# A change to a kernel

A Trainium2 kernel in raw Bass. Each change is traced through the code before it is run; then its result is given, and at the end why.

## The inputs

From the reference program:

~~~python
D_MODEL = 2048
BATCH = 1
SEQ = 1024
DEPTH = 1
D_MIX = D_MODEL
D_CONV = D_MIX // 2
CONV_GROUPS = 8
CONV_WIDTH = 31
D_SSD = D_MIX - D_CONV
SSD_HEAD_DIM = 64
SSD_HEADS = D_SSD // SSD_HEAD_DIM
SSD_GROUPS = 2
SSD_STATE = 128
SSD_CONV_WIDTH = 4
SSD_CHUNK = 128
SSD_XBC = D_SSD + 2 * SSD_GROUPS * SSD_STATE
D_IN_TOTAL = 2 * D_CONV + D_SSD + SSD_XBC + SSD_HEADS
N_EXPERTS = 32
N_EXPERT_GROUPS = 8
EXPERTS_PER_GROUP = N_EXPERTS // N_EXPERT_GROUPS
TOP_K = 2
D_EXPERT = 512
MOE_BLOCK = 128
EPS = 1e-6
kernel_name = "hymba_conformer_ssd_grouped_moe_adaln"
_drawn_inputs = setup_inputs
def setup_inputs(seed: int = 0) -> dict:
    key = jax.random.key(seed)
    ks = jax.random.split(key, 26)
    f32 = jnp.float32
    n = lambda k, s, sc: jax.random.normal(k, s, f32) * sc
    gn = SSD_GROUPS * SSD_STATE
    dt0 = jnp.exp(jax.random.uniform(ks[13], (DEPTH, SSD_HEADS), f32)
                  * (np.log(0.1) - np.log(1e-3)) + np.log(1e-3))
    return {
        "x": n(ks[0], (BATCH, SEQ, D_MODEL), 1.0),
        "c": n(ks[1], (BATCH, D_MODEL), 1.0),
        "w_mod": n(ks[2], (DEPTH, D_MODEL, 6 * D_MODEL), 0.5 * D_MODEL ** -0.5),
        "b_mod": n(ks[3], (DEPTH, 6 * D_MODEL), 0.02),
        "norm1_w": 1.0 + n(ks[4], (DEPTH, D_MODEL), 0.02),
        "w_in": n(ks[5], (DEPTH, D_MODEL, D_IN_TOTAL), D_MODEL ** -0.5),
        "conv_dw_w": n(ks[6], (DEPTH, CONV_WIDTH, D_CONV), CONV_WIDTH ** -0.5),
        "conv_dw_b": n(ks[7], (DEPTH, D_CONV), 0.02),
        "conv_ln_w": 1.0 + n(ks[8], (DEPTH, D_CONV), 0.02),
        "conv_ln_b": n(ks[9], (DEPTH, D_CONV), 0.02),
        "ssd_conv_w": n(ks[10], (DEPTH, SSD_CONV_WIDTH, SSD_XBC), SSD_CONV_WIDTH ** -0.5),
        "ssd_conv_b": n(ks[11], (DEPTH, SSD_XBC), 0.02),
        "a_log": jnp.log(jax.random.uniform(ks[12], (DEPTH, SSD_HEADS), f32, 1.0, 16.0)),
        "dt_bias": dt0 + jnp.log(-jnp.expm1(-dt0)),
        "d_skip": 1.0 + n(ks[14], (DEPTH, SSD_HEADS), 0.02),
        "ssd_norm_w": 1.0 + n(ks[15], (DEPTH, D_SSD), 0.02),
        "w_out": n(ks[16], (DEPTH, D_MIX, D_MODEL), D_MIX ** -0.5),
        "norm2_w": 1.0 + n(ks[17], (DEPTH, D_MODEL), 0.02),
        "w_router": n(ks[18], (D_MODEL, N_EXPERTS), D_MODEL ** -0.5),
        "router_bias": n(ks[19], (N_EXPERTS,), 0.01),
        "w_gate": n(ks[20], (DEPTH, N_EXPERTS, D_MODEL, D_EXPERT), D_MODEL ** -0.5),
        "w_up": n(ks[21], (DEPTH, N_EXPERTS, D_MODEL, D_EXPERT), D_MODEL ** -0.5),
        "w_down": n(ks[22], (DEPTH, N_EXPERTS, D_EXPERT, D_MODEL), D_EXPERT ** -0.5),
        "final_norm_w": 1.0 + n(ks[23], (D_MODEL,), 0.02),
    }
def setup_inputs(seed=0):
    import zlib
    import numpy as np
    out = dict(_drawn_inputs(seed))
    spreads = {}
    factors = {'norm1_w': 3.723,
     'conv_dw_b': 13.842,
     'conv_ln_w': 21.635,
     'conv_ln_b': 23.286,
     'ssd_conv_b': 10.229,
     'd_skip': 51.264,
     'ssd_norm_w': 18.681,
     'final_norm_w': 8.13,
     'norm2_w': 4.422}
    for name, (base, spread) in spreads.items():
        noise = np.random.default_rng([zlib.crc32(name.encode()), seed]).standard_normal(out[name].shape)
        drawn = base * np.exp(spread * noise) if base else spread * noise
        out[name] = __import__('jax').numpy.asarray(drawn.astype(out[name].dtype))
    for name, factor in factors.items():
        out[name] = (out[name] * factor).astype(out[name].dtype)
    return out
~~~

## The kernel

This version passes the check below. Parts that the changes do not touch are left out, as marked.

~~~python
from contextlib import ExitStack
import numpy as np
import concourse.bass as bass
from concourse import mybir
F32 = mybir.dt.float32
U32 = mybir.dt.uint32
I32 = mybir.dt.int32
F32R = mybir.dt.float32r
ALU = mybir.AluOpType
ACT = mybir.ActivationFunctionType
X = mybir.AxisListType.X
ds = bass.ds
P = 128
D = 2048
KT = D // P
SEQ = 1024
# ... lines 17 to 20 left out
TAPS = 31
STAPS = 4
XBC = DS + 4 * P
XT = XBC // P
H = 16
HD = 64
# ... lines 27 to 35 left out
V_TAP, V_CB, V_LNW, V_LNB, V_STAP, V_SB, V_SNW, V_D, NV = 0, 31, 32, 33, 34, 38, 39, 40, 41
class Order:
    def __init__(self, eng, sem, base=0):
        self.eng, self.sem, self.base, self.n = eng, sem, base, 0
    def __call__(self, ins):
        self.n += 1
        ins.then_inc(self.sem, 1)
        self.eng.wait_ge(self.sem, self.base + self.n)
def hybrid_layer(nc, x, c, w_mod, b_mod, norm1_w, w_in, conv_dw_w, conv_dw_b, conv_ln_w, conv_ln_b,
# ... lines 45 to 53 left out
    xbc_d = scratch("xbc_d", (XT, P, SEQ))
    modp_d = scratch("modp_d", (2, P, 1024))
# ... lines 56 to 64 left out
    def sem(name):
        assert name not in sems
# ... lines 67 to 78 left out
    with top:
        ps = top.enter_context(nc.psum_tensor("ps", [P, 8 * 512], F32))
        ident = sb(top, "ident", [P, P])
        ones = sb(top, "ones", [P, P])
# ... lines 83 to 86 left out
        vecs = sb(top, "vecs", [P, XT, NV])
# ... lines 88 to 100 left out
        with ExitStack() as st:
# ... lines 102 to 124 left out
            with nc.Block() as block:
                @block.gpsimd
                def _(pool):
                    pool.memset(vrow[:], 0.0).then_inc(s_vz, 1)
                    pool.memset(ident[:], 0.0).then_inc(s_const, 1)
                    pool.memset(ones[:], 1.0).then_inc(s_const, 1)
# ... lines 131 to 134 left out
                    pool.memset(vecs[:], 0.0).then_inc(s_const, 1)
# ... lines 136 to 143 left out
                def _(sp):
                    with sp.Fori(0, KT // 4) as i:
                        for q in range(4):
                            sp.wait_ge(s_wmfree[q], i)
                            sp.dma_start(wm[:, q, :], wm_v[ds(4 * i + q, 1), :, 0:2 * D].rearrange("a p n -> (a p) n")
                                         ).then_inc(s_wm[q], 16)
                @block.scalar
                def _(act):
# ... lines 152 to 156 left out
                    rows = [(V_TAP, TAPS, DC, conv_dw_w[0]), (V_CB, 1, DC, conv_dw_b), (V_LNW, 1, DC, conv_ln_w),
                            (V_LNB, 1, DC, conv_ln_b), (V_STAP, STAPS, XBC, ssd_conv_w[0]), (V_SB, 1, XBC, ssd_conv_b),
# ... lines 159 to 165 left out
                    with act.Fori(0, TT // 2) as i:
                        for b in range(2):
                            act.wait_ge(s_xn, 2 * i)
                            act.dma_start(xin[:, b, :], x[ds((2 * i + b) * P, P), :]).then_inc(s_x[b], 16)
                        for b in range(2):
                            j = 2 * i + b
                            act.wait_ge(s_x[b], 16 * i + 16)
                            act.activation(junk[:], xin[:, b, :], ACT.Square,
                                           accum_out=ssq[:, ds(j, 1)]).then_inc(s_sqd, 1)
                            act.wait_ge(s_sqd, j + 1)
                            act.activation(std[:, ds(j, 1)], ssq[:, ds(j, 1)], ACT.Sqrt, bias=epsc[:],
                                           scale=1.0 / D).then_inc(s_std, 1)
                            for q in range(4):
                                act.wait_ge(s_xtr, 4 * j + q + 1)
                                act.activation(hT[:, 4 * q:4 * q + 4, ds(j * P, P)],
                                               ps[:, 512 * q:512 * q + 512].rearrange("p (a b) -> p a b", b=P),
                                               ACT.Copy).then_inc(s_xev, 1)
                @block.vector
                def _(dve):
# ... lines 185 to 187 left out
                    with dve.Fori(0, TT // 2) as i:
                        order = Order(dve, o_p0, i * 2)
                        for b in range(2):
                            j = 2 * i + b
                            for q in (2 * b, 2 * b + 1):
                                dve.wait_ge(s_wm[q], 16 * i + 16)
                                dve.scalar_tensor_tensor(out=macc[:], in0=wm[:, q, :], scalar=cact[:, ds(4 * i + q, 1)],
# ... lines 195 to 197 left out
                            order(dve.reciprocal(rstd[:, ds(j, 1)], std[:, ds(j, 1)]))
                            dve.wait_ge(s_xtr, 4 * j)
                            dve.tensor_scalar(xn[:], xin[:, b, :], rstd[:, ds(j, 1)], None, ALU.mult).then_inc(s_xn, 1)
                    order = Order(dve, o_p0, TT)
                    dve.wait_ge(s_vtr, 1)
                    dve.tensor_copy(vecs[:, :, 0:V_D], ps[:, 2560:2560 + XT * V_D].rearrange("p (a b) -> p a b", b=V_D))
                    for r in range(2):
                        dve.tensor_copy(vecs[HD * r:HD * r + HD, 0:CT, V_D],
# ... lines 206 to 212 left out
                def _(pe):
# ... lines 214 to 219 left out
                    with pe.Fori(0, TT) as j:
# ... lines 221 to 227 left out
                            last.then_inc(s_xtr, 1)
                    pe.wait_ge(s_wmfree[3], KT // 4)
                    mv = macc[:].rearrange("p (v m t) -> p v t m", v=2, t=KT)
                    for v in range(2):
                        for t in range(KT):
                            last = pe.matmul(ps[:, 2048 + v * KT + t:2049 + v * KT + t], mv[:, v, t, :],
# ... lines 234 to 240 stand in the diff
            wih = sb(st, "wih", [P, 3, 8, P], F32R)
            wil = sb(st, "wil", [P, 3, 8, P], F32R)
            wm2 = sb(st, "wm2", [P, 2, 1024])
            macc2 = sb(st, "macc2", [P, 1024])
            sg = sb(st, "sg", [P, SEQ])
            u = sb(st, "u", [P, TAPS - 1 + SEQ])
            acc = sb(st, "acc", [P, SEQ])
            dd = sb(st, "dd", [P, SEQ])
            sq = sb(st, "sq", [P, SEQ])
            xpad = sb(st, "xpad", [P, STAPS - 1 + SEQ])
            vcur = sb(st, "vcur", [P, NV])
            vcur3 = sb(st, "vcur3", [P, 3, NV])
            wdh = wih[:, 0, 0:2, :].rearrange("p a (t h) -> p (a t) h", h=H)
            wdl = wil[:, 0, 0:2, :].rearrange("p a (t h) -> p (a t) h", h=H)
# ... lines 255 to 258 left out
            s_w = [sem(f"w_in_loaded{s}") for s in range(3)]
            s_wr, s_wsp = sem("w_in_rounded"), [sem(f"w_in_split{s}") for s in range(3)]
            s_wu = [sem(f"w_in_used{s}") for s in range(3)]
            s_mt, s_mh, s_ml, s_wdr, s_wds = (sem("h_modulated"), sem("h_rounded"), sem("h_split"),
                                              sem("w_dt_rounded"), sem("w_dt_split"))
            mslot = [wm2[:, 0, :], wm2[:, 1, :], sq[:], u[:, TAPS - 1:]]
            s_wm2 = [sem(f"wmod2_loaded{b}") for b in range(4)]
            s_wm2u = [sem(f"wmod2_summed{b}") for b in range(4)]
            s_dtl, s_sig, s_u, s_z, s_conv = (sem("dt_inputs_loaded"), sem("g_sigmoid"), sem("u_ready"),
# ... lines 268 to 270 left out
            s_y, s_zs, s_ys, s_ms = sem("conv_out"), sem("z_stored"), sem("y_stored"), sem("modp_stored")
            s_pad, s_dtc, s_dtt = sem("xbc_padded"), sem("dt_copied"), sem("dt_transposed")
            s_cb, s_xo, s_xs = sem("xbc_conv_done"), sem("xbc_silu"), sem("xbc_stored")
            s_pz, s_dtp, s_dx, s_de, o_p1, o_p1b, o_p1c = (sem("pads_zeroed"), sem("dt_projected"), sem("dt_exp_in"),
                                                    sem("dt_exp_out"), sem("p1a_order"), sem("p1b_order"), sem("p1c_order"))
            wi_v = w_in.rearrange("(p t) n -> p t n", t=KT)
            wm2_v = w_mod.rearrange("(p t) n -> p t n", t=KT)
            with nc.Block() as block:
                @block.sync
                def _(sp):
                    sp.dma_start(dtb[:], bcast(dt_bias, H)).then_inc(s_dtl, 16)
                    sp.dma_start(acol[:], bcast(a_log, H)).then_inc(s_dtl, 16)
                    def load(r, q, col, it):
# ... lines 284 to 286 left out
                        sp.wait_ge(s_wsp[k % 3], 2 * it + k // 3)
                        sp.dma_start(wraw_i[:, k % 3, :, :], wi_v[:, 8 * q:8 * q + 8, ds(col, P)]).then_inc(s_w[k % 3], 16)
                    with sp.Fori(0, NA) as it:
# ... lines 290 to 292 left out
                    for r in range(3):
                        for q in range(2):
                            load(r, q, COL_XBC + r * P, NA)
                    with sp.Fori(1, NB) as it:
                        for r in range(3):
                            for q in range(2):
                                load(r, q, it * (3 * P) + (COL_XBC + r * P), it + NA)
                @block.gpsimd
# ... lines 301 to 315 stand in the diff
                    pool.wait_ge(s_wdr, 1)
                    pool.tensor_tensor(wdl, wdt, wdh.bitcast(F32), ALU.subtract).then_inc(s_wds, 1)
# ... lines 318 to 325 stand in the diff
                            t = 8 * q + k
                            if begin:
                                pe.wait_ge(s_ml, t + 1)
                            for n, (w, x_) in enumerate(((wih, hh), (wih, hl), (wil, hh))):
                                for h in range(2):
                                    last = pe.matmul(ps[:, 1024 * r + 512 * h:1024 * r + 512 * h + 512], w[:, s, k, :],
                                                     x_[:, t, 512 * h:512 * h + 512],
                                                     start=(t == 0 and n == 0), stop=(t == KT - 1 and n == 2))
                        last.then_inc(s_wu[s], 1)
# ... lines 335 to 339 left out
                def pe_mean(pe, n):
                    pe.wait_ge(s_conv, n)
                    pe.wait_ge(s_sd, n - 1)
                    stat(pe, acc, s_mean)
                def pe_var(pe, n):
                    pe.wait_ge(s_sq, n)
                    stat(pe, sq, s_var)
                @block.tensor
# ... lines 348 to 370 stand in the diff
                            proj(pe, r, it + NA)
                    pe.wait_ge(s_wds, 1)
                    pe.wait_ge(s_sd, NA)
                    for h in range(2):
                        for t in range(KT):
                            for n, (w, x_) in enumerate(((wdh, hh), (wdl, hh), (wdh, hl))):
# ... lines 377 to 381 left out
                    pe.wait_ge(s_pad, XT)
                    for j in range(TT):
                        last = pe.transpose(ps[:, j * H:(j + 1) * H], sq[0:H, j * P:(j + 1) * P], ident[0:H, 0:H])
                    last.then_inc(s_dtt, 1)
                def act_square(act, n):
# ... lines 387 to 395 stand in the diff
                    act.wait_ge(s_y, n)
                    act.dma_start(ycv_d[tile, :, :].rearrange("a p n -> (a p) n"), sq[:]).then_inc(s_ys, 16)
                def act_gates(act, it):
                    tile_done(act, 0, it)
                    act.wait_ge(s_zs, 16 * it)
                    act.activation(sg[:], ps[:, 0:1024], ACT.Sigmoid).then_inc(s_sig, 1)
                def act_z(act, it):
                    tile_done(act, 2, it)
                    act.wait_ge(s_u, it + 1)
                    act.activation(sg[:], ps[:, 2048:3072], ACT.Silu).then_inc(s_z, 1)
                    act.wait_ge(s_z, it + 1)
                    act.dma_start(zs_d[ds(it, 1), :, :].rearrange("a p n -> (a p) n"), sg[:]).then_inc(s_zs, 16)
                def act_pad(act, r, it):
# ... lines 409 to 459 stand in the diff
                    act.wait_ge(s_dtp, 1)
                    act.activation(sq[0:H, :], ps[0:H, 3072:4096], ACT.Copy).then_inc(s_dtc, 1)
                    act.wait_ge(s_dx, 1)
                    act.activation(dx[1], dx[1], ACT.Exp).then_inc(s_de, 1)
                    act.wait_ge(s_dx, 2)
                    act.activation(dx[3], dx[2], ACT.Ln).then_inc(s_de, 1)
                    for s, n in ((s_zs, NA), (s_ys, NA), (s_ms, 2), (s_xs, XT)):
                        act.wait_ge(s, 16 * n)
                def dve_centre(dve, n):
                    dve.wait_ge(s_mean, n)
                    dve.wait_ge(s_y, n - 1)
                    dve.tensor_tensor(dd[:], acc[:], ps[:, 3072:4096], ALU.subtract).then_inc(s_d, 1)
                    dve.wait_ge(s_d, n)
                def dve_norm(dve, order, n):
# ... lines 474 to 494 stand in the diff
                        dve.wait_ge(s_ms, b * 16)
                    dve.wait_ge(s_wm2[s], 16 * (row // 4) + 16)
                    if t == 0:
                        ins = dve.tensor_scalar(macc2[:], mslot[s], cact[:, t:t + 1], None, ALU.mult)
                    else:
                        ins = dve.scalar_tensor_tensor(out=macc2[:], in0=mslot[s], scalar=cact[:, t:t + 1],
                                                       in1=macc2[:], op0=ALU.mult, op1=ALU.add)
                    ins.then_inc(s_wm2u[s], 1)
                    dve.wait_ge(s_wm2u[s], row // 4 + 1)
                def dve_xbc(dve, order, r, it):
                    n = 3 * it + r
                    dve.wait_ge(s_pad, n + 1)
                    dve.wait_ge(s_xo, n)
                    order(dve.tensor_scalar(acc[:], xpad[:, 0:SEQ], vcur3[:, r, V_STAP:V_STAP + 1],
                                            vcur3[:, r, V_SB:V_SB + 1], ALU.mult, ALU.add))
                    for k in range(1, STAPS):
                        ins = dve.scalar_tensor_tensor(out=acc[:], in0=xpad[:, k:k + SEQ],
                                                       scalar=vcur3[:, r, V_STAP + k:V_STAP + k + 1],
                                                       in1=acc[:], op0=ALU.mult, op1=ALU.add)
                        if k < STAPS - 1:
                            order(ins)
                    ins.then_inc(s_cb, 1)
                    dve.wait_ge(s_cb, n + 1)
# ... lines 518 to 523 stand in the diff
                            dve.wait_ge(s_ml, t - 1)
                        dve.tensor_scalar(tmp[:], hT[:, t, :], sc1[:, t:t + 1], sh1[:, t:t + 1],
                                          ALU.mult, ALU.add).then_inc(s_mt, 1)
                        if t >= 1:
                            dve.wait_ge(s_mh, t)
                            dve.tensor_tensor(hl[:, t - 1, :], (acc, dd)[(t - 1) % 2][:], hh[:, t - 1, :].bitcast(F32),
                                              ALU.subtract).then_inc(s_ml, 1)
                    dve.wait_ge(s_mh, KT)
                    dve.tensor_tensor(hl[:, KT - 1, :], dd[:], hh[:, KT - 1, :].bitcast(F32), ALU.subtract).then_inc(s_ml, 1)
# ... lines 533 to 562 stand in the diff
                    order(dve.tensor_tensor(v, ps[:, 0:TT * H].rearrange("p (j h) -> p j h", h=H),
                                            dtb[:, None, :].broadcast_to((P, TT, H)), ALU.add))
                    order(dve.tensor_scalar(e, v, -1.0, None, ALU.mult))
                    dve.tensor_tensor(e, v, e, ALU.min).then_inc(s_dx, 1)
                    dve.wait_ge(s_de, 2)
                    dve.tensor_scalar(w, e, 1.0, None, ALU.add).then_inc(s_dx, 1)
# ... lines 569 to 577 left out
                    order(dve.scalar_tensor_tensor(out=da[:], in0=dtt[:], scalar=-1.0,
                                                   in1=acol[:, None, :].broadcast_to((P, TT, H)),
# ... lines 580 to 583 left out
        ysh = sb(ph23, "ysh", [P, CT, SEQ], F32R)
        ysl = sb(ph23, "ysl", [P, CT, SEQ], F32R)
        with ExitStack() as st:
# ... lines 587 to 616 left out
            def col(a, j):
                return a[:, ds(j, 1), :].rearrange("p a h -> p h a") if not isinstance(j, int) else a[:, j, :, None]
            def toks(a, j):
                return a[:, :, ds(j * P, P)] if not isinstance(j, int) else a[:, :, j * P:(j + 1) * P]
            def half(a, g):
                return a[:, 8 * g:8 * g + 8, :]
            with nc.Block() as block:
                @block.sync
                def _(sp):
                    def load(j, b):
                        cols = ds(j * P, P) if not isinstance(j, int) else slice(j * P, (j + 1) * P)
                        sp.dma_start(xc[:, b, :, :], xbc_d[:, :, cols].rearrange("a p n -> p a n")).then_inc(s_ch[b], 16)
# ... lines 629 to 631 left out
                    with sp.Fori(1, TT // 2) as i:
# ... lines 633 to 678 left out
                def pe_sums(pe, j, more):
                    pe.wait_ge(s_ysq, j + 1)
                    pe.wait_ge(s_bt, j + 1 + more)
# ... lines 682 to 701 left out
                def _(pool):
                    def times_tri(j):
                        pool.wait_ge(s_csb[1], j)
                        pool.tensor_tensor(tda[:], tri[:, None, :].broadcast_to((P, H, P)),
                                           col(da, j).broadcast_to((P, H, P)), ALU.mult).then_inc(s_tda, 1)
                    def operands(j, b):
                        for g in range(2):
                            pool.wait_ge(s_ecs[g], j + 1)
                            pool.tensor_tensor(half(ce, g), ecs[:, b, 8 * g:8 * g + 8, :],
                                               xc[:, b, 10 + g:11 + g, :].broadcast_to((P, 8, P)), ALU.mult).then_inc(s_ce[g], 1)
                        pool.wait_ge(s_xd, j + 1)
                        pool.wait_ge(s_ops[1], j + 1)
                        pool.tensor_tensor(xdd[:], xd[:], dcol[:, :, None].broadcast_to((P, H, HD)), ALU.mult).then_inc(s_xdd, 1)
                        for g in range(2):
                            pool.wait_ge(s_yr[g], j)
                        pool.tensor_tensor(dxv[:], xc[:, b, 0:CT, :],
                                           vecs[:, 0:CT, V_D:V_D + 1].broadcast_to((P, CT, P)), ALU.mult).then_inc(s_dx, 1)
                    def step(j, b, more=True, tri_too=True):
# ... lines 720 to 724 left out
                        pool.tensor_tensor(toks(ysl, j), yn[:], toks(ysh, j).bitcast(F32), ALU.subtract).then_inc(s_yo, 1)
# ... lines 726 to 735 left out
                def _(act):
                    def operands(j, b):
                        act.wait_ge(s_cs, j + 1)
                        act.wait_ge(s_sp, j)
                        act.activation(btok[:].rearrange("p a b -> p (a b)"), ps[:, 3584:3840], ACT.Copy).then_inc(s_bt, 1)
# ... lines 741 to 747 left out
                    def step(j, b, more=True):
# ... lines 749 to 758 left out
                        act.activation(toks(ysh, j), yn[:], ACT.Copy).then_inc(s_yh, 1)
# ... lines 760 to 767 left out
                def _(dve):
                    def operands(order, j, b):
# ... lines 770 to 772 left out
                        dve.tensor_tensor(cbm[:], ps[:, 3072:3328].rearrange("p (g l) -> p g l", g=2),
                                          tri[:, None, :].broadcast_to((P, 2, P)), ALU.mult).then_inc(s_cbm, 1)
# ... lines 775 to 780 left out
                        dve.tensor_tensor(xd[:], ps[:, 2048:3072].rearrange("p (h d) -> p h d", d=HD),
                                          col(dtt, j).broadcast_to((P, H, HD)), ALU.mult).then_inc(s_xd, 1)
                        dve.wait_ge(s_cbm, j + 1)
                        for g in range(2):
                            dve.wait_ge(s_ee[g], j + 1)
                            ins = dve.tensor_copy(dcol[:, 8 * g:8 * g + 8], ee[:, 8 * g:8 * g + 8, P - 1])
# ... lines 787 to 790 left out
                    def outputs(order, j, b):
                        for g in range(2):
# ... lines 793 to 795 left out
                            for r, lo in ((0, 0), (1, HD)):
                                ins = dve.tensor_tensor(yv[lo:lo + HD, 4 * g:4 * g + 4, :], yp[lo:lo + HD, :, r, :],
# ... lines 798 to 800 left out
                            ins.then_inc(s_yr[g], 1)
# ... lines 802 to 809 left out
                    def finish(order, j):
# ... lines 811 to 813 left out
                        for g in range(2):
                            ins = dve.tensor_tensor(yn[:, 4 * g:4 * g + 4, :], yv[:, 4 * g:4 * g + 4, :],
# ... lines 816 to 840 left out
        with ExitStack() as st:
# ... lines 842 to 870 left out
            with nc.Block() as block:
                @block.sync
                def _(sp):
                    for q in range(2):
                        sp.dma_start(slot3[:, q, :], modp_d[q, :, :]).then_inc(s_mp, 16)
                    sp.dma_start(g1row[:], bcast(b_mod[:, 2 * D:3 * D], D)).then_inc(s_mp, 16)
                    with sp.Fori(0, 4) as n:
                        for i, k in enumerate(KORD):
                            sp.lower_val((n * 512 + k * (P * D)) * 4)
                            sp.wait_ge(s_wos[i % 2], 8 * n + max(0, i // 2 - 1))
                            sp.dma_start(wraw_o[:, i % 4, :], wo_v[:, k, ds(n * 512, 512)]).then_inc(s_wo[i % 4], 16)
                @block.gpsimd
                def _(pool):
                    with pool.Fori(0, 4) as n:
                        for i in range(KT):
# ... lines 886 to 888 left out
                            pool.tensor_tensor(woh[:, s, :].rearrange("p (a b) -> p a b", b=P),
                                               wraw_o[:, i % 4, :].rearrange("p (a b) -> p a b", b=P),
                                               ones[:, None, :].broadcast_to((P, 4, P)), ALU.mult).then_inc(s_wor, 1)
                            pool.wait_ge(s_wor, KT * n + i + 1)
                            pool.tensor_tensor(wol[:, s, :], wraw_o[:, i % 4, :], woh[:, s, :].bitcast(F32),
                                               ALU.subtract).then_inc(s_wos[s], 1)
# ... lines 895 to 918 left out
                def _(act):
                    act.wait_ge(s_row, 1)
                    for t in range(CT):
# ... lines 922 to 925 left out
                        act.activation(ych[:, t, :], slot3[:, t % 3, :], ACT.Copy).then_inc(s_yhi, 1)
# ... lines 927 to 931 left out
                    with act.Fori(0, 4) as n:
# ... lines 933 to 937 left out
                        for s in range(TT):
                            act.lower_val(n * (512 * 4))
                            act.wait_ge(s_x1[s], 16 * n)
                            act.dma_start(xr[:, s, :], x[s * P:(s + 1) * P, ds(n * 512, 512)]).then_inc(s_xr[s], 16)
                        for v in range(3):
                            for q in range(KT // 2):
# ... lines 944 to 946 left out
                                act.dma_start(slot3[:, i % 3, :].rearrange("p (t n) -> p t n", t=2),
                                              wm3_v[:, 2 * q:2 * q + 2, ds(n * 512 + (3 + v) * D, 512)]).then_inc(s_m3[i % 3], 16)
                        for v in range(3):
# ... lines 950 to 952 left out
                            act.dma_start(modq_d[v, :, ds(n * 512, 512)], macc3[:, v, :]).then_inc(s_ms3, 16)
                        for j in range(TT):
                            act.lower_val(n * (512 * 4))
                            act.wait_ge(s_res, TT * n + j + 1)
                            act.dma_start(x1_d[j * P:(j + 1) * P, ds(n * 512, 512)], xr[:, j, :]).then_inc(s_x1[j], 16)
                            act.wait_ge(s_sqp, TT * n + j)
                            act.activation(sqj[:], xr[:, j, :], ACT.Square,
                                           accum_out=ssqp[:, j, ds(n, 1)]).then_inc(s_sqp, 1)
# ... lines 961 to 964 left out
                def _(dve):
# ... lines 966 to 972 left out
                    for t in range(CT):
                        dve.wait_ge(s_yhi, t + 1)
                        dve.tensor_tensor(ycl[:, t, :], slot3[:, t % 3, :], ych[:, t, :].bitcast(F32),
                                          ALU.subtract).then_inc(s_ylo, 1)
# ... lines 977 to 1014 left out
        with ExitStack() as st:
# ... lines 1016 to 1028 left out
            s_nr, s_wr = sem("norm2_w_loaded"), sem("w_router_loaded")
# ... lines 1030 to 1034 left out
            with nc.Block() as block:
                @block.sync
                def _(sp):
# ... lines 1038 to 1046 left out
                    sp.dma_start(wr[:], w_router.rearrange("(p t) e -> p t e", t=KT)).then_inc(s_wr, 16)
# ... lines 1048 to 1052 left out
                def _(act):
                    act.wait_ge(s_sq2, 1)
                    act.activation(std2[:], ssq2[:], ACT.Sqrt, bias=epsc[:], scale=1.0 / D).then_inc(s_std2, 1)
                    for n, dst in ((1, rows[:, 0, :]), (2, g2row[:])):
                        act.wait_ge(s_mr, n + 1)
                        act.activation(dst, ps[:, 2048 * (n % 2):2048 * (n % 2) + 2048], ACT.Copy).then_inc(s_mrd, 1)
                    with act.Fori(0, TT // 2) as i:
                        for b in range(2):
                            j = 2 * i + b
                            act.wait_ge(s_lg, j)
                            for q in range(4):
                                act.wait_ge(s_h2t, 4 * j + q + 1)
                                act.activation(h2T[:, 4 * q:4 * q + 4, :].rearrange("p a b -> p (a b)"),
                                               ps[:, 512 * q:512 * q + 512], ACT.Copy).then_inc(s_h2e, 1)
# ... lines 1067 to 1070 left out
                def _(pool):
                    with pool.Fori(0, TT // 2) as i:
                        for b in range(2):
                            pool.lower_val((2 * i + b) * (P * D * 4))
                            pool.wait_ge(s_h2, 2 * i + b + 1)
                            pool.dma_start(h2_d[ds((2 * i + b) * P, P), :], h2c[:, b, :]).then_inc(s_h2s[b], 16)
# ... lines 1077 to 1102 left out
                def _(pe):
# ... lines 1104 to 1111 left out
                    pe.wait_ge(s_wr, 16)
# ... lines 1113 to 1131 left out
        NP, NRAW, NSPL = 12, 6, 4
# ... lines 1133 to 1142 left out
        with ExitStack() as st:
# ... lines 1144 to 1168 left out
            with nc.Block() as block:
                @block.sync
                def _(sp):
                    sp.dma_start(biasr[:], row_of(router_bias).broadcast_to((P, E))).then_inc(s_bi, 16)
                    sp.wait_ge(s_zt, 2)
                    sp.dma_start(ybuf_d[2 * SEQ:2 * SEQ + BLK, :], ztail[:]).then_inc(s_zts, 16)
                    sp.dma_start(tok_d[2 * SEQ:2 * SEQ + BLK, :], ztok[:]).then_inc(s_zts, 16)
# ... lines 1176 to 1198 left out
                def _(pe):
# ... lines 1200 to 1202 left out
                    pe.matmul(ps[:, 512:512 + TT * E], ones[:], rhs, start=True, stop=True).then_inc(s_pre, 1)
# ... lines 1204 to 1294 left out
        with ExitStack() as st:
# ... lines 1296 to 1308 left out
            s_wsp = [sem(f"expert_w_split{s}") for s in range(NRAW)]
            s_wu = [sem(f"expert_w_used{s}") for s in range(NSPL)]
# ... lines 1311 to 1323 left out
            with nc.Block() as block:
                @block.sync
                def _(sp):
                    n = item_count(sp)
                    e = sp.value_load(items_d[0:1, 0:1], min_val=0, max_val=E - 1)
                    for s in range(NRAW, NP):
                        sp.wait_ge(s_wsp[s % NRAW], s // NRAW)
                        load_piece(sp, e, s)
                    with sp.Fori(1, n) as i:
                        e = sp.value_load(items_d[ds(i, 1), 0:1], min_val=0, max_val=E - 1)
                        sp.lower_val(e * (D * FE * 4))
                        for s in range(NP):
                            sp.wait_ge(s_wsp[s % NRAW], i * (NP // NRAW) + s // NRAW)
# ... lines 1337 to 1341 left out
                def _(pool):
                    n = item_count(pool)
                    row = pool.value_load(items_d[0:1, 1:2], min_val=0, max_val=2 * SEQ - 1)
                    pool.dma_start(tix[:], tok_d[ds(row, BLK), :]).then_inc(s_ti, 16)
                    pool.wait_ge(s_ti, 16)
                    gather(pool)
                    with pool.Fori(0, n) as i:
                        nxt = first_row(pool, i + 1)
                        pool.wait_ge(s_xr2, 16 * i + 16)
                        pool.dma_start(tix[:], tok_d[ds(nxt, BLK), :]).then_inc(s_ti, 16)
# ... lines 1352 to 1354 left out
                        pool.tensor_tensor(pace[:], ones[:, 0:1], ones[:, 0:1], ALU.mult).then_inc(s_pace, 1)
# ... lines 1356 to 1368 left out
                def split_ready(pe, i, s):
                    pe.wait_ge(s_wsp[s % NRAW], i * (NP // NRAW) + s // NRAW + 1)
                @block.tensor
                def _(pe):
                    n = item_count(pe)
                    transpose_rows(pe, 1)
                    with pe.Fori(0, n) as i:
                        pe.wait_ge(s_xlo, i + 1)
                        for s in range(8):
# ... lines 1378 to 1386 left out
                            last.then_inc(s_wu[s % NSPL], 1)
# ... lines 1388 to 1406 left out
                def round_w(act, i, s):
                    act.wait_ge(s_we[s % NRAW], i * (16 * (NP // NRAW)) + 16 * (s // NRAW + 1))
                    act.wait_ge(s_wu[s % NSPL], i * (NP // NSPL) + s // NSPL)
                    act.activation(whi[:, s % NSPL, :], wraw[:, s % NRAW, :], ACT.Copy).then_inc(s_whi, 1)
# ... lines 1411 to 1413 left out
                def put_out(act, i):
                    row = first_row(act, i)
# ... lines 1416 to 1450 left out
                def split_w(dve, i, s):
                    dve.wait_ge(s_whi, i * NP + s + 1)
                    dve.tensor_tensor(wlo[:, s % NSPL, :], wraw[:, s % NRAW, :], whi[:, s % NSPL, :].bitcast(F32),
                                      ALU.subtract).then_inc(s_wsp[s % NRAW], 1)
# ... lines 1455 to 1578 left out
~~~

## The check

Each version is built for the chip and then run in the instruction-level simulator with its race detector on. The run must end, and the outputs must be finite and agree with the reference within bounds. A version can fail by a data race, a semaphore race, a deadlock, NaN or inf, wrong values, a read of memory that it has not written, or a refusal by the build. The simulator fills memory that was never written with NaN and refuses most reads of bytes that still belong to an earlier tile.

## Change 1, to the kernel above

~~~diff
--- before.py
+++ after.py
@@ -234,7 +234,7 @@
                                              ones[:, 0:1], start=True, stop=True)
                     last.then_inc(s_mcol, 1)
         NA, NB = CT, XT // 3
-        ROWS, AHEAD = (0, 10, 21, 2 * KT), 4
+        ROWS, AHEAD = 3, 4
         with ExitStack() as st:
             hh = sb(st, "hh", [P, KT, SEQ], F32R)
             wraw_i = sb(st, "wraw_i", [P, 3, 8, P])
@@ -301,15 +301,6 @@
                 def _(pool):
                     pool.memset(u[:, 0:TAPS - 1], 0.0).then_inc(s_pz, 1)
                     pool.memset(xpad[:, 0:STAPS - 1], 0.0).then_inc(s_pz, 1)
-                    with pool.Fori(0, NA + NB) as it:
-                        for k in range(6):
-                            s = k % 3
-                            pool.wait_ge(s_w[s], 32 * it + 16 * (k // 3) + 16)
-                            pool.wait_ge(s_wu[s], 2 * it + k // 3)
-                            pool.tensor_tensor(wih[:, s, :, :], wraw_i[:, s, :, :], ones[:, None, :].broadcast_to((P, 8, P)), ALU.mult).then_inc(s_wr, 1)
-                            pool.wait_ge(s_wr, 6 * it + k + 1)
-                            pool.tensor_tensor(wil[:, s, :, :], wraw_i[:, s, :, :], wih[:, s, :, :].bitcast(F32),
-                                               ALU.subtract).then_inc(s_wsp[s], 1)
                     pool.wait_ge(s_dtl, 48)
                     pool.wait_ge(s_wu[0], 2 * (NA + NB))
                     pool.tensor_copy(wdh, wdt).then_inc(s_wdr, 1)
@@ -318,8 +309,18 @@
                 def tile_done(eng, r, it):
                     k = 2 * r + 1
                     eng.wait_ge(s_wu[k % 3], 2 * it + k // 3 + 1)
-                def proj(pe, r, it, begin=False):
-                    for q in range(2):
+                def round_w(act, k, it):
+                    s = k % 3
+                    act.wait_ge(s_w[s], 32 * it + 16 * (k // 3) + 16)
+                    act.wait_ge(s_wu[s], 2 * it + k // 3)
+                    act.activation(wih[:, s, :, :], wraw_i[:, s, :, :], ACT.Copy).then_inc(s_wr, 1)
+                def split_w(dve, k, it):
+                    s = k % 3
+                    dve.wait_ge(s_wr, 6 * it + k + 1)
+                    dve.tensor_tensor(wil[:, s, :, :], wraw_i[:, s, :, :], wih[:, s, :, :].bitcast(F32),
+                                      ALU.subtract).then_inc(s_wsp[s], 1)
+                def proj(pe, r, it, begin=False, halves=(0, 1)):
+                    for q in halves:
                         s = (2 * r + q) % 3
                         pe.wait_ge(s_wsp[s], 2 * it + (2 * r + q) // 3 + 1)
                         for k in range(8):
@@ -348,23 +349,19 @@
                 def _(pe):
                     for r in range(3):
                         proj(pe, r, 0, begin=(r == 0))
-                    with pe.Fori(1, NA) as it:
+                    def three(it):
                         pe.wait_ge(s_sig, it)
                         proj(pe, 0, it)
-                        pe_mean(pe, it)
                         pe.wait_ge(s_u, it)
                         proj(pe, 1, it)
+                        pe_mean(pe, it)
+                        pe.wait_ge(s_z, it)
+                        proj(pe, 2, it, halves=(0,))
                         pe_var(pe, it)
-                        pe.wait_ge(s_z, it)
-                        proj(pe, 2, it)
-                    pe.wait_ge(s_sig, NA)
-                    proj(pe, 0, NA)
-                    pe_mean(pe, NA)
-                    pe.wait_ge(s_u, NA)
-                    proj(pe, 1, NA)
-                    pe_var(pe, NA)
-                    pe.wait_ge(s_z, NA)
-                    proj(pe, 2, NA)
+                        proj(pe, 2, it, halves=(1,))
+                    with pe.Fori(1, NA) as it:
+                        three(it)
+                    three(NA)
                     with pe.Fori(1, NB) as it:
                         for r in range(3):
                             pe.wait_ge(s_pad, 3 * it - 2 + r)
@@ -387,9 +384,10 @@
                     act.wait_ge(s_d, n)
                     act.wait_ge(s_ys, 16 * (n - 1))
                     act.activation(sq[:], dd[:], ACT.Square).then_inc(s_sq, 1)
-                def act_finish(act, n, tile):
+                def act_sd(act, n):
                     act.wait_ge(s_var, n)
                     act.activation(sq[:], ps[:, 3072:4096], ACT.Sqrt, bias=epsc[:]).then_inc(s_sd, 1)
+                def act_finish(act, n, tile):
                     act.wait_ge(s_nrm, n)
                     act.activation(sq[:], dd[:], ACT.Silu, scale=vecs[:, tile, V_LNW:V_LNW + 1].rearrange("p a b -> p (a b)"),
                                    bias=vecs[:, tile, V_LNB:V_LNB + 1].rearrange("p a b -> p (a b)")).then_inc(s_y, 1)
@@ -409,51 +407,101 @@
                     tile_done(act, r, it + NA)
                     act.wait_ge(s_cb, 3 * it + r)
                     act.activation(xpad[:, STAPS - 1:], ps[:, 1024 * r:1024 * r + 1024], ACT.Copy).then_inc(s_pad, 1)
-                def act_mod(act, rows_):
-                    for row in rows_:
-                        b, t, s = row // KT, row % KT, row % 4
-                        if row < 2 * KT:
-                            if row >= 4:
-                                act.wait_ge(s_wm2u[s], row // 4)
-                            act.dma_start(mslot[s], wm2_v[:, t, b * 1024 + 2 * D:(b + 1) * 1024 + 2 * D]).then_inc(s_wm2[s], 16)
-                        if row % KT == 3 and row > KT:
-                            act.wait_ge(s_wm2u[3], (row - 3) // 4)
-                            act.dma_start(modp_d[b - 1, :, :], macc2[:]).then_inc(s_ms, 16)
+                def load_mod(act, row):
+                    if row < 2 * KT:
+                        b, t, m = row // KT, row % KT, row % 4
+                        if row >= 4:
+                            act.wait_ge(s_wm2u[m], row // 4)
+                        act.dma_start(mslot[m], wm2_v[:, t, b * 1024 + 2 * D:(b + 1) * 1024 + 2 * D]).then_inc(s_wm2[m], 16)
+                def store_mod(act, b):
+                    act.wait_ge(s_wm2u[3], (b + 1) * (KT // 4))
+                    act.dma_start(modp_d[b, :, :], macc2[:]).then_inc(s_ms, 16)
                 def act_xbc(act, r, it):
                     n = 3 * it + r
                     act.wait_ge(s_cb, n + 1)
                     act.wait_ge(s_xs, 16 * n)
                     act.activation(sg[:], acc[:], ACT.Silu).then_inc(s_xo, 1)
                     act.wait_ge(s_xo, n + 1)
-                    act.dma_start(xbc_d[ds(n, 1), :, :].rearrange("a p n -> (a p) n"), sg[:]).then_inc(s_xs, 16)
+                    act.dma_start(xbc_d[n, :, :], sg[:]).then_inc(s_xs, 16)
                 @block.scalar
                 def _(act):
+                    for k in range(3):
+                        round_w(act, k, 0)
                     for t in range(KT):
                         act.wait_ge(s_mt, t + 1)
                         act.activation(hh[:, t, :], (acc, dd)[t % 2][:], ACT.Copy).then_inc(s_mh, 1)
+                    def conv_step(it, first=False, last=False):
+                        n = it
+                        round_w(act, 0, it + 1)
+                        if not first:
+                            act_square(act, n)
+                        round_w(act, 1, it + 1)
+                        if not first:
+                            act_sd(act, n)
+                        round_w(act, 2, it + 1)
+                        act_z(act, it)
+                        if not first:
+                            act_finish(act, n, ds(it - 1, 1))
+                        round_w(act, 3, it + 1)
+                        if last:
+                            act_pad(act, 0, 0)
+                        else:
+                            act_gates(act, it + 1)
+                        round_w(act, 4, it + 1)
+                        round_w(act, 5, it + 1)
+                    round_w(act, 3, 0)
                     act_gates(act, 0)
-                    act_z(act, 0)
-                    with act.Fori(1, NA) as it:
-                        act_gates(act, it)
-                        act_square(act, it)
-                        act_z(act, it)
-                        act_finish(act, it, ds(it - 1, 1))
+                    round_w(act, 4, 0)
+                    round_w(act, 5, 0)
+                    conv_step(0, first=True)
+                    with act.Fori(1, NA - 1) as it:
+                        conv_step(it)
+                    conv_step(NA - 1, last=True)
                     act.wait_ge(s_zs, 16 * NA)
-                    act_pad(act, 0, 0)
+                    round_w(act, 0, NA + 1)
                     act_square(act, NA)
+                    round_w(act, 1, NA + 1)
+                    act_sd(act, NA)
                     act_finish(act, NA, ds(NA - 1, 1))
                     act.dma_start(wdt, wi_v[:, :, COL_DT:COL_DT + H], allow_slow_non_contiguous=True).then_inc(s_dtl, 16)
-                    act_mod(act, range(AHEAD))
+                    act.wait_ge(s_ys, 16 * NA)
+                    for row in range(AHEAD):
+                        load_mod(act, row)
+                    def tile_mods(n):
+                        for row in range(ROWS * n + AHEAD, ROWS * (n + 1) + AHEAD):
+                            load_mod(act, row)
+                        for b in range(2):
+                            if ROWS * n <= KT * (b + 1) - 1 < ROWS * (n + 1):
+                                store_mod(act, b)
                     act_xbc(act, 0, 0)
-                    for r in (1, 2):
-                        act_pad(act, r, 0)
-                        act_mod(act, range(ROWS[r - 1] + AHEAD, ROWS[r] + AHEAD))
-                        act_xbc(act, r, 0)
-                    act_mod(act, range(ROWS[2] + AHEAD, ROWS[3] + AHEAD))
-                    with act.Fori(1, NB) as it:
-                        for r in range(3):
-                            act_pad(act, r, it)
-                            act_xbc(act, r, it)
+                    round_w(act, 2, NA + 1)
+                    tile_mods(0)
+                    act_pad(act, 1, 0)
+                    act_xbc(act, 1, 0)
+                    tile_mods(1)
+                    act_pad(act, 2, 0)
+                    act_xbc(act, 2, 0)
+                    tile_mods(2)
+                    for i in range(1, NB):
+                        more = i + 1 < NB
+                        round_w(act, 3, NA + i)
+                        act_pad(act, 0, i)
+                        round_w(act, 4, NA + i)
+                        act_xbc(act, 0, i)
+                        tile_mods(3 * i)
+                        round_w(act, 5, NA + i)
+                        act_pad(act, 1, i)
+                        if more:
+                            round_w(act, 0, NA + i + 1)
+                        act_xbc(act, 1, i)
+                        tile_mods(3 * i + 1)
+                        if more:
+                            round_w(act, 1, NA + i + 1)
+                        act_pad(act, 2, i)
+                        if more:
+                            round_w(act, 2, NA + i + 1)
+                        act_xbc(act, 2, i)
+                        tile_mods(3 * i + 2)
                     act.wait_ge(s_dtl, 48)
                     act.activation(acol[:], acol[:], ACT.Exp).then_inc(s_de, 1)
                     act.wait_ge(s_wm2u[2], 2 * KT // 4)
@@ -474,21 +522,41 @@
                     dve.wait_ge(s_sd, n)
                     order(dve.reciprocal(sq[:], sq[:]))
                     dve.tensor_tensor(dd[:], dd[:], sq[:], ALU.mult).then_inc(s_nrm, 1)
-                def dve_conv(dve, order, it):
+                def dve_gate(dve, order, it):
                     order(dve.tensor_copy(vcur[:], vecs[:, ds(it, 1), :].rearrange("p a n -> p (a n)")))
                     tile_done(dve, 1, it)
                     dve.wait_ge(s_sig, it + 1)
                     dve.tensor_tensor(u[:, TAPS - 1:], ps[:, 1024:2048], sg[:], ALU.mult).then_inc(s_u, 1)
-                    dve.wait_ge(s_u, it + 1)
-                    order(dve.tensor_scalar(acc[:], u[:, 0:SEQ], vcur[:, V_TAP:V_TAP + 1], vcur[:, V_CB:V_CB + 1],
-                                            ALU.mult, ALU.add))
-                    for k in range(1, TAPS):
+                def dve_taps(dve, order, it, k0, k1):
+                    for k in range(k0, k1):
+                        if k == 0:
+                            dve.wait_ge(s_u, it + 1)
+                            order(dve.tensor_scalar(acc[:], u[:, 0:SEQ], vcur[:, V_TAP:V_TAP + 1], vcur[:, V_CB:V_CB + 1],
+                                                    ALU.mult, ALU.add))
+                            continue
                         ins = dve.scalar_tensor_tensor(out=acc[:], in0=u[:, k:k + SEQ], scalar=vcur[:, V_TAP + k:V_TAP + k + 1],
                                                        in1=acc[:], op0=ALU.mult, op1=ALU.add)
                         if k < TAPS - 1:
                             order(ins)
-                    ins.then_inc(s_conv, 1)
-                    dve.wait_ge(s_conv, it + 1)
+                        else:
+                            ins.then_inc(s_conv, 1)
+                            dve.wait_ge(s_conv, it + 1)
+                def dve_conv(dve, order, it, first=False):
+                    dve_gate(dve, order, it)
+                    split_w(dve, 0, it + 1)
+                    if not first:
+                        dve_centre(dve, it)
+                    dve_taps(dve, order, it, 0, 7)
+                    split_w(dve, 1, it + 1)
+                    dve_taps(dve, order, it, 7, 15)
+                    if not first:
+                        dve_norm(dve, order, it)
+                    split_w(dve, 2, it + 1)
+                    dve_taps(dve, order, it, 15, 23)
+                    split_w(dve, 3, it + 1)
+                    dve_taps(dve, order, it, 23, TAPS)
+                    split_w(dve, 4, it + 1)
+                    split_w(dve, 5, it + 1)
                 def dve_mod(dve, row):
                     b, t, s = row // KT, row % KT, row % 4
                     if t == 0 and b > 0:
@@ -518,6 +586,8 @@
                 @block.vector
                 def _(dve):
                     per_it = TAPS + 1
+                    for k in range(3):
+                        split_w(dve, k, 0)
                     for t in range(KT):
                         tmp = (acc, dd)[t % 2]
                         if t >= 2:
@@ -533,30 +603,48 @@
                     dve.wait_ge(s_ml, KT)
                     dve.wait_ge(s_pz, 2)
                     order = Order(dve, o_p1)
-                    dve_conv(dve, order, 0)
+                    for k in range(3, 6):
+                        split_w(dve, k, 0)
+                    dve_conv(dve, order, 0, first=True)
                     first = order.n
                     with dve.Fori(1, NA) as it:
                         order = Order(dve, o_p1, it * per_it - (per_it - first))
-                        dve_centre(dve, it)
                         dve_conv(dve, order, it)
-                        dve_norm(dve, order, it)
                         assert order.n == per_it
                     order = Order(dve, o_p1, first + (NA - 1) * per_it)
+                    split_w(dve, 0, NA + 1)
                     dve_centre(dve, NA)
-                    per_b = 3 * (STAPS - 1) + 1
                     orderb = Order(dve, o_p1b)
                     orderb(dve.tensor_copy(vcur3[:], vecs[:, 0:3, :]))
+                    split_w(dve, 1, NA + 1)
                     dve_norm(dve, order, NA)
-                    for r in range(3):
-                        dve_xbc(dve, orderb, r, 0)
-                        for row in range(ROWS[r], ROWS[r + 1]):
+                    def tile_mods(n):
+                        for row in range(ROWS * n, min(ROWS * (n + 1), 2 * KT)):
                             dve_mod(dve, row)
-                    assert orderb.n == per_b
-                    with dve.Fori(1, NB) as it:
-                        orderb = Order(dve, o_p1b, it * per_b)
-                        orderb(dve.tensor_copy(vcur3[:], vecs[:, ds(3 * it, 3), :]))
-                        for r in range(3):
-                            dve_xbc(dve, orderb, r, it)
+                    dve_xbc(dve, orderb, 0, 0)
+                    split_w(dve, 2, NA + 1)
+                    tile_mods(0)
+                    dve_xbc(dve, orderb, 1, 0)
+                    tile_mods(1)
+                    dve_xbc(dve, orderb, 2, 0)
+                    tile_mods(2)
+                    for i in range(1, NB):
+                        more = i + 1 < NB
+                        split_w(dve, 3, NA + i)
+                        orderb(dve.tensor_copy(vcur3[:], vecs[:, 3 * i:3 * i + 3, :]))
+                        split_w(dve, 4, NA + i)
+                        dve_xbc(dve, orderb, 0, i)
+                        tile_mods(3 * i)
+                        split_w(dve, 5, NA + i)
+                        if more:
+                            split_w(dve, 0, NA + i + 1)
+                        dve_xbc(dve, orderb, 1, i)
+                        tile_mods(3 * i + 1)
+                        if more:
+                            split_w(dve, 1, NA + i + 1)
+                            split_w(dve, 2, NA + i + 1)
+                        dve_xbc(dve, orderb, 2, i)
+                        tile_mods(3 * i + 2)
                     order = Order(dve, o_p1c)
                     dve.wait_ge(s_dtt, 1)
                     v, e, w, l, m = dx
~~~

### Trace

1. Hunks in order.
   - `ROWS, AHEAD = 3, 4` replaces a tuple of row bounds.
   - The pool loop that wrote `wih`/`wil` and incremented `s_wr`/`s_wsp` goes.
   - `round_w` (ScalarE) and `split_w` (VectorE) take over, on the same slots and semaphores. `proj` gains `halves`.
   - The PE order becomes `three(it)`, with `pe_mean` after tile 1 and `pe_var` between the halves of tile 2.
   - `act_finish` splits into `act_sd` and `act_finish`.
   - `act_mod` becomes `load_mod` plus `store_mod`. The ScalarE program is re-ordered, and the xbc loop is unrolled.
   - `dve_conv` splits into gate and tap ranges with splits between them. The VectorE xbc loop is unrolled, with `tile_mods(n)` after each tile.

2. Sizes: KT = 16. The eight conv tiles give NA = 8, and XT = 12 gives NB = 4. So `it` runs 0 to 11 and the xbc tile number n = 3*i + r also runs 0 to 11.

3. Are the rounds complete and in `s_wr` order? ScalarE does 0,1,2 then 3,4,5 of it 0; `conv_step(it)` does 0..5 of it+1, up to it 8. Then come 0,1,2 of 9, and for i = 1..3 the pieces 3,4,5 of 8+i and 0,1,2 of 9+i while `more`. That is 72 rounds in increasing k. VectorE's splits come in the same order, so `s_wr >= 6*it+k+1` names the right round.

4. Can `round_w` overwrite `wih` while an earlier split or matmul reads it? `act.wait_ge(s_wu[s], 2*it + k//3)` counts PE uses of the slot. PE had waited on `s_wsp`, which follows the split that reads `wih`. The split's write of `wil` follows `s_wr`, hence the same wait. `wraw_i` is reloaded after `s_wsp`, and the split follows the round. The slots are ordered.

5. Is the ScalarE copy legal for rounding to F32R? `ACT.Copy` from SBUF to an F32R tile is the form already used for `hh`. The skill's ScalarE page lists a plain copy among the engine's operations, and both operands are SBUF.

6. Conv start. Round 3 of it 0 needs `s_wu[0] >= 1` (piece 0 used), and pieces 0 to 2 were split before modulation. `act_gates(0)` needs piece 1. Rounds 4 and 5 need pieces 1 and 2. VectorE splits 3,4,5, then the gate needs piece 3. `conv_step(0)` rounds 0,1,2 of it 1, needing pieces 3,4,5 of it 0. PE runs those without other gates. No cycle appears.

7. Middle trip, it = 1. PE needs `s_sig >= 1`, then pieces 0 and 1, `s_u >= 1`, then pieces 2 and 3, the mean (`s_conv >= 1`), `s_z >= 1`, then piece 4, and `pe_var` on `s_sq >= 1`. VectorE does gate 1, split 0 of it 2, centre 1 on `s_mean >= 1`. ScalarE does round 0, square 1, round 1 (`s_wu[1] >= 4`, piece 4, ahead of `pe_var`), `act_sd`, round 2 (`s_wu[2] >= 4`, piece 5, after `pe_var`). `dve_norm` needs `s_sd`, and split 2 comes after it. `act_finish` needs `s_nrm`, issued before split 2. All of this moves.

8. Memory in that trip: could taps overwrite `acc` early? `dve_centre` ends with `dve.wait_ge(s_d, n)` and had waited for `s_mean`, so both readers are finished. Banks 6 and 7: the mean is read before `s_d`, then square, then `pe_var`; the next mean waits for `s_sd`. `dd` is rewritten only after `s_y >= n-1`. These places are ordered.

9. Last conv step. `act_pad(0,0)` replaces the gates and needs piece 1 of it 8. `three(8)` needs `s_sig >= 8`, `s_u >= 8` and `s_z >= 8`, all reached in `conv_step(7)`. Square 8, sd 8 and finish 8 follow as in step 7. `act.wait_ge(s_ys, 16 * NA)` guards `sq` before row 2 is loaded into it.

10. Modulation rows. VectorE handles rows 3n..3n+2 in `tile_mods(n)`; ScalarE loads rows 3n+4..3n+6, each after `s_wm2u[m] >= row // 4`. For n = 0, loads 4,5,6 need rows 0,1,2 summed, which VectorE does in its tile 0. For n = 4, loads 16,17,18 need rows 12,13,14, again the same tile. These close.

11. Where is `macc2` stored, and who waits for it? In `dve_mod`, row 16 has t = 0 and b = 1, so it first executes `dve.wait_ge(s_ms, b * 16)`, needing `s_ms >= 16`. The only producer is `store_mod(act, 0)`, called when `ROWS * n <= KT * (b + 1) - 1 < ROWS * (n + 1)`. For b = 0 that is 3n <= 15 < 3n+3, so n = 5.

12. ScalarE at n = 5 runs the load loop first: rows `range(19, 22)`.
   - Row 19: m = 3, wait `s_wm2u[3] >= 4`, met by rows 3, 7, 11, 15. VectorE sums row 15 first in its tile 5, so this passes.
   - Row 20: m = 0, wait `s_wm2u[0] >= 5`. The increments come from rows 0, 4, 8, 12 and 16, so the fifth is row 16.

   VectorE's row 16 is held on `s_ms >= 16`, and `store_mod(act, 0)` stands after the load loop on the same ScalarE stream. ScalarE waits for row 16, and row 16 waits for a store that ScalarE has not reached.

13. Could something break the cycle? The removed code stored under `row % KT == 3 and row > KT`, directly after the load of row 19 and before row 20; that placement is gone. No other line increments `s_ms`, and VectorE cannot skip its wait because its stream is in order. The values 4 and 5 are fixed by Python, so every schedule meets it.

14. Is n = 5 reached (i = 1, r = 2)? Round 3 of it 9 needs piece 0, with PE gated on `s_pad >= 1`. Round 0 of it 10 needs piece 3, split just before. Round 1 needs piece 4, with `s_pad >= 3` already met. Round 2 needs piece 5. `act_xbc(act, 2, 1)` waits for `s_cb >= 6`, which `dve_xbc` gives before its tile 5 mods. `xpad` is guarded by `s_cb` and `sg` by `s_xs`. ScalarE therefore arrives at the load loop of tile 5. The aliases of `wdt` and `dx` are in lines left out; `wdt`'s load keeps its place after `act_finish(NA)`.

15. Weighing: the slot hand-over, PSUM banks and re-ordered conv pipeline close on printed waits. The certain fault is the cycle of steps 11 to 13, ScalarE on `s_wm2u[0] >= 5` against VectorE on `s_ms >= 16` at xbc tile 5. The forecast is that the run stops there with instructions waiting for ever, and no earlier race was found.

Verdict before the run: it deadlocks (chance of passing: 3 in 100).

### Result

The version deadlocked.

~~~text
DeadlockException: Deadlock detected!
simulate(): machine quiescent with 44 timeline(s) still parked — deadlock:
  core 0 I-1673: parked on SemWait { wait: SyncWait { sync_type: semaphore, id: 128, ant_name: Some("w_in_split0"), wait_mode: sem_ge_reg, wait_value: None, wait_reg: Some("PE_tmp_1670") }, receive_overhead_ns: 29 }
  core 0 I-1690: pa
~~~

## Trying a fix

Steps 11 to 13 found it. The cut message shows PE on `w_in_split0`, likely piece 3 of `it` 10: ScalarE waits for `s_wm2u[0] >= 5`, VectorE for `s_ms >= 16`. A repair must issue `store_mod(act, 0)` before row 20's load; swapping the loops does so.

~~~diff
--- before.py
+++ after.py
@@ -469,9 +469,9 @@
                         load_mod(act, row)
                     def tile_mods(n):
-                        for row in range(ROWS * n + AHEAD, ROWS * (n + 1) + AHEAD):
-                            load_mod(act, row)
                         for b in range(2):
                             if ROWS * n <= KT * (b + 1) - 1 < ROWS * (n + 1):
                                 store_mod(act, b)
+                        for row in range(ROWS * n + AHEAD, ROWS * (n + 1) + AHEAD):
+                            load_mod(act, row)
                     act_xbc(act, 0, 0)
                     round_w(act, 2, NA + 1)
~~~

At n = 5 the store needs only row 15, which VectorE sums first in that tile from data loaded at n = 3. The store then frees row 16, and row 16 frees load 20. At n = 10 the store needs row 31, loaded at n = 9, and no load remains. No count or size changes. The remaining risk is a race in the re-ordered conv pipeline or an alias in left-out lines; both look unlikely. Chance of passing: 88 in 100.

The patched version passed the check.

The run confirms that the cycle is gone and that the re-ordered conv pipeline passes the check with the left-out lines in place; it was not run on a chip. The patch cures the fault. It adds no wait: the store and load 19 both wait for `s_wm2u[3] >= 4`, so against the order before change 1 only load 19 has moved behind the store. Against change 1 as it failed, loads 19 to 21 have. No part of the change is given up.

## Why change 1 failed

The rule that decides the case comes from the code: ScalarE's program is in order, so a store that VectorE waits for must not stand behind a load that waits for a sum which VectorE makes only after that store. Before the change, `row % KT == 3 and row > KT` kept the store directly after row 19.

A chip would hang too (not run): the circular waits are in the program itself, and the Trainium skill's page "Debugging Trainium Hangs" lists unsatisfiable semaphore waits as a cause.

The trace in hindsight. The forecast was right, by the real cause. Step 12 decided it, with step 13 correctly naming the lost placement.

Step 9 is false in "all reached in `conv_step(7)`". `act_gates(0)` gives `s_sig` 1 and `conv_step(6)` calls `act_gates(7)`, so `s_sig` reaches 8 there; `s_u` 8 comes from VectorE's `dve_gate` for tile 7. Only `s_z` reaches 8 in `conv_step(7)`. The conclusion of step 9 stands.

Step 14 left the `wdt` and `dx` aliases open as unprinted. The patched version passed the check with the rest of the change in place, so under that check the conv reordering, the slot hand-over and those aliases did no harm.

To carry over. When loads with slot-reuse waits and a store of the accumulator are regrouped on one in-order engine, check at the tile where the accumulator restarts that the store is issued before any load whose wait needs a sum made after the restart.
